# A change to a kernel

A Trainium2 kernel in Tile. Each change is traced through the code before it is run; then its result is given, and at the end why.

## The inputs

From the reference program:

~~~python
D_MODEL = 2048
BATCH = 1
SEQ = 256
DEPTH = 2
GRID_W = 64
CTX_LEN = 256
N_MIXERS = 3
HEAD_DIM = 128
N_HEADS = D_MODEL // HEAD_DIM
N_KV_HEADS = 4
GQA_GROUP = N_HEADS // N_KV_HEADS
Q_BLOCK = 128
ROPE_THETA = 10000.0
D_FF = -(-8 * D_MODEL // (3 * 256)) * 256
HYENA_EMB = 33
HYENA_ORDER = 64
HYENA_FAST_DECAY = 0.3
HYENA_SLOW_DECAY = 1.5
HYENA_TARGET = 1e-2
N_MOD = 6
NORM_EPS = 1e-6
F32 = jnp.float32
kernel_name = 'hybrid_hyena_shortconv_gqa_dit_trunk'
_drawn_inputs = setup_inputs
def setup_inputs(seed: int = 0) -> dict:
    key = jax.random.key(seed)
    n_a = len(range(0, DEPTH, N_MIXERS))
    n_b = len(range(1, DEPTH, N_MIXERS))
    n_c = len(range(2, DEPTH, N_MIXERS))
    keys = iter(jax.random.split(key, 40))
    def nrm(shape, scale):
        return jax.random.normal(next(keys), shape, F32) * scale
    d, f = D_MODEL, D_FF
    qkv_cols = (N_HEADS + 2 * N_KV_HEADS) * HEAD_DIM
    return {
        'x': nrm((BATCH, SEQ, d), 1.0),
        'c': nrm((BATCH, d), 1.0),
        'ctx': nrm((BATCH, CTX_LEN, d), 1.0),
        'c_ctx': nrm((d,), 1.0),
        'norm1_g': 1.0 + nrm((DEPTH, d), 0.02),
        'norm2_g': 1.0 + nrm((DEPTH, d), 0.02),
        'w_mod': nrm((DEPTH, d, N_MOD * d), 0.5 * d ** -0.5),
        'b_mod': nrm((DEPTH, N_MOD * d), 0.02),
        'ffn_w_gate': nrm((DEPTH, d, f), d ** -0.5),
        'ffn_w_up': nrm((DEPTH, d, f), d ** -0.5),
        'ffn_w_down': nrm((DEPTH, f, d), f ** -0.5),
        'hy_w_in': nrm((n_a, d, 3 * d), d ** -0.5),
        'hy_b_in': nrm((n_a, 3 * d), 0.02),
        'hy_short_w': nrm((n_a, 3, 3 * d), 3 ** -0.5),
        'hy_short_b': nrm((n_a, 3 * d), 0.02),
        'hy_f_w1': nrm((n_a, HYENA_EMB, HYENA_ORDER), HYENA_EMB ** -0.5),
        'hy_f_b1': nrm((n_a, HYENA_ORDER), 0.1),
        'hy_f_w2': nrm((n_a, HYENA_ORDER, HYENA_ORDER), HYENA_ORDER ** -0.5),
        'hy_f_b2': nrm((n_a, HYENA_ORDER), 0.1),
        'hy_f_w3': nrm((n_a, HYENA_ORDER, HYENA_ORDER), HYENA_ORDER ** -0.5),
        'hy_f_b3': nrm((n_a, HYENA_ORDER), 0.1),
        'hy_f_w4': nrm((n_a, HYENA_ORDER, 2 * d), 0.01),
        'hy_f_freq': 1.0 + nrm((n_a, HYENA_ORDER), 0.02),
        'hy_skip': nrm((n_a, d), 1.0),
        'hy_w_out': nrm((n_a, d, d), d ** -0.5),
        'hy_b_out': nrm((n_a, d), 0.02),
        'sc_w_in': nrm((n_b, d, 3 * d), d ** -0.5),
        'sc_conv_w': nrm((n_b, 3, d), 3 ** -0.5),
        'sc_w_out': nrm((n_b, d, d), d ** -0.5),
        'at_w_qkv': nrm((n_c, d, qkv_cols), d ** -0.5),
        'at_q_g': 1.0 + nrm((n_c, HEAD_DIM), 0.02),
        'at_k_g': 1.0 + nrm((n_c, HEAD_DIM), 0.02),
        'at_w_o': nrm((n_c, d, d), d ** -0.5),
        'final_g': 1.0 + nrm((d,), 0.02),
    }
def setup_inputs(seed=0):
    import zlib
    import numpy as np
    out = dict(_drawn_inputs(seed))
    spreads = {}
    factors = {'norm1_g': 2.882,
     'norm2_g': 6.739,
     'hy_b_in': 3.446,
     'hy_short_b': 3.93,
     'hy_f_b1': 3.921,
     'hy_f_b2': 3.534,
     'hy_f_b3': 2.883,
     'hy_f_freq': 8.0,
     'hy_b_out': 45.847,
     'final_g': 8.09}
    for name, (base, spread) in spreads.items():
        noise = np.random.default_rng([zlib.crc32(name.encode()), seed]).standard_normal(out[name].shape)
        drawn = base * np.exp(spread * noise) if base else spread * noise
        out[name] = jnp.asarray(drawn.astype(out[name].dtype))
    for name, factor in factors.items():
        out[name] = (out[name] * factor).astype(out[name].dtype)
    return out
~~~

## The kernel

This version passes the check below. Parts that the changes do not touch are left out, as marked.

~~~python
import math
from contextlib import ExitStack, nullcontext
import numpy as np
import concourse.bass as bass
import concourse.tile as tile
from concourse import mybir
from concourse.masks import make_identity
from concourse._compat import with_exitstack
F32 = mybir.dt.float32
F32R = mybir.dt.float32r
I32 = mybir.dt.int32
AF = mybir.ActivationFunctionType
ALU = mybir.AluOpType
P = 128
D = 2048
KT = D // P
T = 256
FF = 5632
NFA, NFB = 24, 20
G = 4
EPS = 1e-6
# ... lines 22 to 38 stand in the diff
PI2_1 = 6.28125
PI2_2 = 0.0019350051879882812
PI2_3 = 2.0 * math.pi - PI2_1 - PI2_2
_VEC = [
    ("n1g", 2 * KT), ("n2g", 2 * KT), ("bmod", 2 * 6 * KT), ("hbin", 3 * KT),
    ("hsw", 9 * KT), ("hsb", 3 * KT), ("hbo", KT), ("scw", 3 * KT), ("fg", KT),
]
NV = sum(n for _, n in _VEC)
VOFF = {}
_o = 0
for _n, _c in _VEC:
# ... lines 50 to 64 stand in the diff
    def urgent(n):
        return tc.high_priority(n) if n else nullcontext()
    def nm(s):
        uid[0] += 1
        return f"{s}_{uid[0]}"
    def S(shape, dt=F32, name="s"):
        return slot.tile(shape, dt, tag="slot", name=nm(name))
    def t1(name="t1", dt=F32):
        return tmp.tile([P, T], dt, tag="t1", name=nm(name))
    def t2(name="t2", dt=F32):
        return tmp.tile([P, 512], dt, tag="t2", name=nm(name), bufs=4)
# ... lines 76 to 99 stand in the diff
    ones = cst.tile([P, P], F32, name="ones")
    nc.vector.memset(ones, 1.0)
    ident = cst.tile([P, P], F32, name="ident")
# ... lines 103 to 110 stand in the diff
    NU = 4
    upad = []
    for i in range(NU):
        u = cst.tile([P, T + 2], F32, name=f"upad{i}")
        nc.gpsimd.memset(u, 0.0)
        upad.append(u)
    ucount = [0]
# ... lines 118 to 120 left out
    macc, mval, msc = {}, {}, {}
    for l in range(2):
        for m in range(6):
            macc[l, m] = cst.tile([P, KT, 2], F32, name=f"macc{l}_{m}")
            mval[l, m] = cst.tile([P, KT], F32, name=f"mval{l}_{m}")
# ... lines 126 to 135 left out
    for kb in range(4):
        for m in (1, 0):
            for kt in range(4 * kb, 4 * kb + 4):
                for h in range(2):
                    fin = (kt == 4 * kb + 3 and h == 1)
                    mod_list.append((0, m, kt, h, (4 * kb, 4 * kb + 4) if fin else None))
    for l, ms in ((0, (2,)), (0, (4, 3)), (0, (5,)), (1, (1, 0)), (1, (2,)), (1, (4, 3)), (1, (5,))):
        for kb in range(4):
# ... lines 144 to 148 left out
    def emit_mods(n):
        for _ in range(n):
            if mod_pos[0] >= len(mod_list):
                return
            l, m, kt, h, fin = mod_list[mod_pos[0]]
            mod_pos[0] += 1
            r = rawp.tile([P, 1024], F32, tag="raw", name=nm("mraw"))
            nc.sync.dma_start(out=r, in_=A["wm"][l, m, kt, h])
            nc.vector.scalar_tensor_tensor(
                out=r, in0=r, scalar=1.0, in1=cb[:, h * 1024:(h + 1) * 1024],
                op0=ALU.mult, op1=ALU.mult, accum_out=macc[l, m][:, kt, h:h + 1])
            if fin:
                mod_finish(l, m, *fin)
    def mods_through(n):
        emit_mods(max(0, n - mod_pos[0]))
    mod_end = {(e[0], e[1], e[2] // 4): i + 1 for i, e in enumerate(mod_list)}
    def need_mods(l, m, kb=3):
        mods_through(mod_end[l, m, kb])
    def split(dst_hi, dst_lo, src):
# ... lines 168 to 186 stand in the diff
        emit_mods(n)
    bg = []
    def flush_bg():
        while bg:
            bg.pop(0)()
    def next_chunk():
        i = spos[0]
        spos[0] += 1
        while semit[0] < min(i + LA + 1, len(stream)):
            emit_chunk(semit[0])
            semit[0] += 1
# ... lines 198 to 221 stand in the diff
        for _ in range(3):
# ... lines 223 to 229 stand in the diff
            for i, c in enumerate(cols):
                nc.tensor.matmul(p[:, h:h + 1], c, ones[:, 0:1], start=(i == 0), stop=(i == len(cols) - 1))
# ... lines 232 to 244 stand in the diff
        def fin(raw=False):
            q = ps("pr")
            nc.tensor.matmul(q[:, 0:T], ones, d, start=True, stop=True)
            if raw:
                return q[:, 0:T]
            r = cst.tile([P, T], F32, tag="rstd", name=nm("rstd"), bufs=1)
            nc.scalar.copy(out=r, in_=q[:, 0:T])
            return r
        return fin
    class Acc:
        def __init__(self):
            self.t = None
        def add(self, x4):
            sq = S([P, 4, T], F32, "sq")
            nc.scalar.activation(out=sq, in_=x4, func=AF.Square)
            h = t2("sqh").rearrange("p (a b) -> p a b", a=2)
            nc.vector.tensor_tensor(out=h, in0=sq[:, 0:2, :], in1=sq[:, 2:4, :], op=ALU.add)
            if self.t is None:
                self.t = S([P, 2, T], F32, "ssacc")
# ... lines 264 to 282 stand in the diff
            kt = 4 * kb + j
# ... lines 284 to 312 stand in the diff
    def load_filter(b):
        w4 = S([P, 512], F32, "w4")
        nc.sync.dma_start(out=w4, in_=A["w4"][b])
        sk = tmp.tile([1, 512], F32, tag="t2", name=nm("skip"), bufs=4)
        nc.sync.dma_start(out=sk, in_=A["hy_skip"][0:1, b * 512:(b + 1) * 512])
        w4t.append(w4)
        skt.append(sk)
    def sin_task(i):
        if i == 0:
            st0["h"] = sin_layer(fw1, zT, 0, L_ORD)
        elif i == 1:
            st0["h"] = sin_layer(fw2, st0["h"], 1, L_ORD)
# ... lines 325 to 331 stand in the diff
    x0 = []
    def load_x(kb):
# ... lines 334 to 352 stand in the diff
        nc.sync.dma_start(out=kdt["kd"], in_=A["k_kd"])
        kdt["dec"] = S([P, 2, 512], F32, "dec")
# ... lines 355 to 367 stand in the diff
        kt = S([P, 2, 512], F32, "Kspec")
        for j in range(2):
# ... lines 370 to 376 stand in the diff
        Kb[b].append(kt)
    def load_m():
        r = rawp.tile([P, 1024], F32, tag="raw", name=nm("draw"))
        nc.sync.dma_start(out=r, in_=A["k_m"])
        split(m_hi, m_lo, r)
    def a_task(kb):
        make_a(acts0, kb, x0[kb], st0["r"], 0, True)
    def seq(*steps):
        for s in steps:
            if isinstance(s, int):
# ... lines 387 to 398 stand in the diff
        a_task(kb)
    segs = []
# ... lines 401 to 407 stand in the diff
    def stage1(g):
        def run():
            pss = four_ps()
            lin(pss, a0, 0, KB1, True, True)
            pt = S([P, 4, T], F32, "part")
            for n in range(G):
                nc.scalar.activation(out=pt[:, n, :], in_=pss[n][:, 0:T], func=AF.Identity, bias=V("hbin", g * 4 + n))
            part[g] = pt
        return run
# ... lines 417 to 422 stand in the diff
        need_mods(0, 0, kb)
        a_task(kb)
    segs.insert(len(segs) - len(s1_groups) // 2 + 1, Seg(lambda: bg.append(lambda: late_act(2))))
    segs.append(Seg(lambda: late_act(3)))
    segs.append(Seg(load_m))
    def conv(u, out_ap, w, b_ap):
        c = t1("cv")
        if b_ap is None:
            nc.scalar.activation(out=c, in_=u[:, 1:T + 1], func=AF.Copy, scale=w(1))
# ... lines 432 to 438 left out
    x1c, x0c, vx, vT, Y, Z0 = {}, {}, {}, {}, {}, {}
    def stage2_part(g, dst, hooks={}):
        def run():
            pss = four_ps()
            lin(pss, a0, KB1, KT, True, True, hooks)
            pt = part.pop(g)
            o = S([P, 4, T], F32, "x1c")
            for n in range(G):
                u = next_upad()
                nc.vector.tensor_tensor(out=u[:, 1:T + 1], in0=pss[n][:, 0:T], in1=pt[:, n, :], op=ALU.add)
                hconv(u, o[:, n, :], g * 4 + n)
                if dst is vx:
                    nc.vector.tensor_tensor(out=o[:, n, :], in0=o[:, n, :], in1=x1c[g - 8][:, n, :], op=ALU.mult)
            dst[g % 4] = o
        return run
# ... lines 454 to 464 stand in the diff
    def seg_T(b):
        def run():
            h, l = S([P, 2, 512], F32R, "vTh"), S([P, 2, 512], F32R, "vTl")
            for t in range(2):
                pt = ps("pT")
                for n in range(G):
                    nc.tensor.transpose(out=pt[:, n * P:(n + 1) * P], in_=vx[b][:, n, t * P:(t + 1) * P], identity=ident)
                split(h[:, t, :], l[:, t, :], pt)
            vT[b] = (h, l)
        return run
    def seg_D(b):
        def run():
            h, l = vT.pop(b)
            U = []
            for f in range(4):
                pu = ps("pU")
                which, j = f // 2, f % 2
                for t in range(2):
                    c0 = which * 512 + t * 256 + j * P
                    wh, wl = m_hi[:, c0:c0 + P], m_lo[:, c0:c0 + P]
# ... lines 485 to 491 left out
            for j in range(2):
                for which in range(2):
                    a, c = t2("ym"), t2("yn")
                    k1, k2 = (Kc, Ks) if which == 0 else (Ks, Kc)
# ... lines 496 to 501 left out
    def seg_I(b):
        def run():
            yh, yl = Y.pop(b)
            z = S([P, 4, T], F32, "z")
            for n in range(G):
                pz = ps("pz")
                o = pz[:, 0:T]
                i = 0
                for which in range(2):
                    for j in range(2):
                        c0 = which * 512 + j * 256
                        mh, ml = m_hi[:, c0:c0 + 256], m_lo[:, c0:c0 + 256]
                        wh = yh[which][:, j, n * P:(n + 1) * P]
                        wl = yl[which][:, j, n * P:(n + 1) * P]
                        nc.tensor.matmul(o, wh, mh, start=(i == 0), stop=False)
                        nc.tensor.matmul(o, wh, ml, start=False, stop=False)
# ... lines 518 to 538 stand in the diff
            xt = S([P, 4, T], F32, "xres")
            nc.sync.dma_start(out=xt, in_=A["xT"][:, 4 * kb:4 * kb + 4, :])
            xres.append(xt)
    def bias_xres(ng):
        need_mods(0, 2, ng)
        gb = cst.tile([P, 4], F32, tag="gb", name=nm("gb"), bufs=2)
        nc.vector.tensor_tensor(out=gb, in0=mval[0, 2][:, 4 * ng:4 * ng + 4], in1=V("hbo", 4 * ng, 4), op=ALU.mult)
        for j in range(4):
            xa = xres[ng][:, j, :]
# ... lines 548 to 557 stand in the diff
            self.l, self.key = l, key
            self.sc, self.sh = (1, 0) if first else (4, 3)
            self.first = first
            self.h, self.lo = {}, {}
            self.done = 0
            self.pts = []
            entries[key] = self
        def prep(self, i):
            l, k0, n = self.l, 3 * i, min(3, KD - 3 * i)
            need_mods(l, self.sh, (k0 + n - 1) // 4)
            f = S([P, 3, XW], F32, "xs")[:, 0:n, :]
            for j in range(n):
                kt = k0 + j
                nc.scalar.activation(out=f[:, j, 0:T], in_=xres[kt // 4][:, kt % 4, :], func=AF.Copy,
                                     scale=msc[l, self.sc][:, kt:kt + 1])
            nc.vector.tensor_copy(out=f[:, :, T:XW],
                                  in_=mval[l, self.sh][:, k0:k0 + n].unsqueeze(2).to_broadcast([P, n, XW - T]))
            self.h[i], self.lo[i] = S([P, 3, XW], F32R, "xsh")[:, 0:n, :], S([P, 3, XW], F32R, "xsl")[:, 0:n, :]
            split(self.h[i], self.lo[i], f)
        def after(self, ng):
            while 3 * self.done < KD and PREP <= ng:
# ... lines 579 to 598 stand in the diff
            if i == 0:
                hooks = {HS: self.stats}
            else:
                hooks = {HR: self.stats2}
                for j, kb in enumerate(order[:3 - HR]):
                    hooks[HR + 1 + j] = lambda kb=kb: self.act(kb)
            lin(pss, self.rhs, 0, KD, True, True, hooks, XW)
# ... lines 606 to 608 left out
            pt = S([P, 4, T], F32, "pt")
# ... lines 610 to 618 left out
    def plain_part(rhs, k1):
        pss = four_ps()
        lin(pss, rhs, 0, k1, True, True)
        pt = S([P, 4, T], F32, "pt")
        for n in range(G):
            nc.scalar.copy(out=pt[:, n, :], in_=pss[n][:, 0:T])
        return pt, None
    def combine(o, acc, pc, n):
        pt, col = pc
        if col is None:
            nc.vector.tensor_tensor(out=o, in0=acc, in1=pt[:, n, :], op=ALU.add)
        else:
# ... lines 631 to 645 stand in the diff
            entries[key].after(ng)
        if key == "fin" and ng < 3:
            bg.append(lambda: final_scale(ng))
    def wout_seg(name, ng, ks, rhs, l, gate, key, nk, box, mods):
        k0, k1 = ks
# ... lines 651 to 664 stand in the diff
    segs.append(w0(0, (0, 12)))
    segs.append(Seg(seg_I(3)))
    segs.append(w0(0, (12, 16)))
    for ng in range(1, 4):
        segs.append(w0(ng, (0, 16)))
    def ffn(l, key_in, key_out, mods, mods0, nsplit):
        H, part2 = {}, {}
        en = Entry(l, False, key_in)
        def gu_part(g):
            def run():
                part2[g] = en.group(g, (0, 1) if nsplit > 2 else (2, 3, 0, 1)) if g < 2 else plain_part(en.get, KD)
            return Seg(run, [A["wgu"][l, g, c] for c in range(KD // 2)], mods0 if g > 1 else 0.0)
        def gu(g, k0):
            def run():
                if nsplit > 2 and g == 0:
# ... lines 680 to 700 stand in the diff
        f0 = 0
        for ph, nf in enumerate((NFA, NFB)):
# ... lines 703 to 717 stand in the diff
    ffn(0, "n2_0", "n1_1", MF0, MA, NSPLIT)
    e1 = Entry(1, True, "n1_1")
    gcS, cvS, Z1, psc = {}, {}, {}, {}
    def sc_part(i):
        def run():
            psc[i] = e1.group(i, (2, 3, 0, 1))
        return Seg(run, [A["sw_in"][(4, 8)[i], c] for c in range(KD // 2)], 0.0)
    segs.append(sc_part(0))
    segs.append(sc_part(1))
    def sc_seg(kind, b):
# ... lines 728 to 767 stand in the diff
    ffn(1, "n2_1", "fin", 0.2, 0.0, 2)
    def final_scale(kb):
        for j in range(4):
            xa = xres[kb][:, j, :]
# ... lines 772 to 778 stand in the diff
                nc.vector.tensor_tensor(out=o, in0=xres[kb][:, 2 * c:2 * c + 2, :],
                                        in1=r.unsqueeze(1).to_broadcast([P, 2, T]), op=ALU.mult)
# ... lines 781 to 788 stand in the diff
def _chunks(w):
    k, n = w.shape
    return np.ascontiguousarray(
        w.reshape(k // 256, 2, P, n // 512, 512).transpose(3, 0, 2, 1, 4)).reshape(n // 512, k // 256, P, 1024)
def _cols(v):
    return np.ascontiguousarray(v.reshape(-1, P).T)
def _shape_constants():
# ... lines 796 to 799 left out
    fb = np.linspace(1e-4, bands - 1, bands).astype(f32)[None, :]
# ... lines 801 to 807 left out
    dcol = np.exp(-t.astype(np.float64) * step * 512.0 * np.arange(4)[None, :]).astype(f32)
# ... lines 809 to 812 left out
    kd = np.concatenate([pack(np.cos(np.outer(lag, th))), pack(np.sin(np.outer(lag, th)))], axis=1)
# ... lines 814 to 821 left out
def kernel(**inputs):
# ... lines 823 to 825 left out
    arr = {
# ... lines 827 to 841 left out
        "wgu": np.stack([
            _chunks(np.stack([I["ffn_w_gate"][l].reshape(D, FF // 256, 256),
                              I["ffn_w_up"][l].reshape(D, FF // 256, 256)], axis=2).reshape(D, 2 * FF))
            for l in range(2)]),
        "wd": np.stack([_chunks(I["ffn_w_down"][l]) for l in range(2)]),
        "w4": np.ascontiguousarray(I["hy_f_w4"][0].reshape(L_ORD, 2, 4, 512).transpose(2, 1, 0, 3)).reshape(4, P, 512),
    }
    for k in ("hy_f_w1", "hy_f_w2", "hy_skip"):
        arr[k] = np.ascontiguousarray(I[k])
    arr.update(_shape_constants())
    nc = bacc.Bacc("TRN2", target_bir_lowering=False, num_devices=1)
# ... lines 853 to 859 stand in the diff
    return np.ascontiguousarray(got.transpose(2, 1, 0).reshape(1, T, D))
~~~

## The check

Each version is built for the chip and then run in the instruction-level simulator with its race detector on. The run must end, and the outputs must be finite and agree with the reference within bounds. A version can fail by a data race, a semaphore race, a deadlock, NaN or inf, wrong values, a read of memory that it has not written, or a refusal by the build. The simulator fills memory that was never written with NaN and refuses most reads of bytes that still belong to an earlier tile. Tile gives a tile its slot at its first write; tiles of one tag take their slots in the order in which the code first writes them, while other ready work may be reordered; a deadlock over slots is found when the kernel is built.

## Change 1, to the kernel above

~~~diff
--- before.py
+++ after.py
@@ -22,17 +22,17 @@
 L_EMB = 33
 L_ORD = 64
 KB1 = 8
+NLO = 4
 KD = 8
 NSPLIT = 10
-HM = 0.6
-HMO = 0.8
+HM = 0.5
+HMO = 1.0
 PREP = 2
-MF0, MA, ML1 = 0.57, 0.9, 0.66
+NX0 = 0
+MF0, MA, ML1 = 0.58, 0.9, 0.6
 HP = 0
 HS, HR = 2, 1
 HT, HD, HI = 1, 1, 4
-NAT = 0
-NATZ = 0
 XW = T + 2
 RSQRT_MAGIC = float(0x5F3759DF)
 ROUND_MAGIC = 12582912.0
@@ -50,15 +50,15 @@
     VOFF[_n] = _o
     _o += _c
 class Seg:
-    def __init__(self, fn, chunks=(), mods=0.0, native=0):
-        self.fn, self.chunks, self.mods, self.native = fn, list(chunks), mods, native
+    def __init__(self, fn, chunks=(), mods=0.0):
+        self.fn, self.chunks, self.mods = fn, list(chunks), mods
 @with_exitstack
 def trunk_kernel(ctx: ExitStack, tc: tile.TileContext, A, out):
     nc = tc.nc
     cst = ctx.enter_context(tc.tile_pool(name="cst", bufs=1))
     rawp = ctx.enter_context(tc.tile_pool(name="rawp", bufs=7))
-    hilo = ctx.enter_context(tc.tile_pool(name="hilo", bufs=3))
-    slot = ctx.enter_context(tc.tile_pool(name="slot", bufs=29))
+    hilo = ctx.enter_context(tc.tile_pool(name="hilo", bufs=4))
+    slot = ctx.enter_context(tc.tile_pool(name="slot", bufs=28))
     tmp = ctx.enter_context(tc.tile_pool(name="tmp", bufs=6))
     psp = ctx.enter_context(tc.tile_pool(name="psp", bufs=8, space=bass.MemoryType.PSUM))
     uid = [0]
@@ -76,24 +76,28 @@
     def ps(name="ps"):
         return psp.tile([P, 512], F32, tag="ps", name=nm(name))
     crow = []
-    for i in range(2):
-        r = S([1, 1024], F32, "crow")
-        nc.sync.dma_start(out=r, in_=A["c"][:, i * 1024:(i + 1) * 1024])
-        crow.append(r)
-    zT = cst.tile([L_EMB, T], F32, name="zT")
+    def load_c():
+        for i in range(2):
+            r = S([1, 1024], F32, "crow")
+            nc.sync.dma_start(out=r, in_=A["c"][:, i * 1024:(i + 1) * 1024])
+            crow.append(r)
+    fpar, fhid = S([P, 1024], F32, "fpar"), S([P, 1024], F32, "fhid")
+    zT = fpar[0:L_EMB, 0:T]
+    fw1 = fpar[0:L_EMB, 256:256 + L_ORD]
+    fw2 = fpar[0:L_ORD, 384:384 + L_ORD]
+    fw3 = fpar[0:L_ORD, 512:512 + P]
+    fcol = cst.tile([P, 4], F32, name="fcol")
     nc.sync.dma_start(out=zT, in_=A["k_zT"])
-    fw1 = cst.tile([L_EMB, L_ORD], F32, name="fw1")
     nc.sync.dma_start(out=fw1, in_=A["hy_f_w1"][0])
-    fcol = cst.tile([P, 4], F32, name="fcol")
     nc.sync.dma_start(out=fcol, in_=A["f_cols"])
-    fw2 = cst.tile([L_ORD, L_ORD], F32, name="fw2")
+    load_c()
     nc.sync.dma_start(out=fw2, in_=A["hy_f_w2"][0])
-    fw3 = cst.tile([L_ORD, P], F32, name="fw3")
     nc.sync.dma_start(out=fw3, in_=A["f_w3x2"])
     vec = cst.tile([P, NV], F32, name="vec")
-    nc.sync.dma_start(out=vec, in_=A["vecs"])
     dcol = cst.tile([P, 2, 4], F32, name="dcol")
-    nc.sync.dma_start(out=dcol, in_=A["k_dcol"])
+    def load_cols():
+        nc.sync.dma_start(out=dcol, in_=A["k_dcol"])
+        nc.sync.dma_start(out=vec, in_=A["vecs"])
     def V(name, i=0, n=1):
         o = VOFF[name] + i
         return vec[:, o:o + n]
@@ -103,8 +107,10 @@
     make_identity(nc, ident)
     epsc = cst.tile([P, 1], F32, name="epsc")
     nc.vector.memset(epsc, EPS)
+    fb = cst.tile([P, 3], F32, name="fb")
+    nc.vector.tensor_scalar(out=fb, in0=fcol[:, 0:3], scalar1=fcol[:, 3:4], scalar2=None, op0=ALU.mult)
     cb = cst.tile([P, D], F32, name="cb")
-    for i in range(4):
+    def c_task(i):
         pc = ps("pc")
         nc.tensor.matmul(pc, ones[0:1, :], crow[i // 2][:, (i % 2) * 512:(i % 2 + 1) * 512], start=True, stop=True)
         nc.scalar.activation(out=cb[:, i * 512:(i + 1) * 512], in_=pc, func=AF.Silu)
@@ -168,19 +174,16 @@
         nc.scalar.copy(out=dst_hi, in_=src)
         nc.vector.tensor_tensor(out=dst_lo, in0=src, in1=dst_hi.bitcast(F32), op=ALU.subtract)
     stream, spos, semit, ready = [], [0], [0], {}
-    LA = 2
+    LA = 3
     credit = [0.0]
     def emit_chunk(i):
-        ap, mods, native = stream[i]
+        ap, mods = stream[i]
         r = rawp.tile([P, 1024], F32, tag="raw", name=nm("wraw"))
         nc.sync.dma_start(out=r, in_=ap)
-        if native:
-            ready[i] = (r, None)
-        else:
-            hi = hilo.tile([P, 1024], F32R, tag="hi", name=nm("whi"))
-            lo = hilo.tile([P, 1024], F32R, tag="lo", name=nm("wlo"))
-            split(hi, lo, r)
-            ready[i] = (hi, lo)
+        hi = hilo.tile([P, 1024], F32R, tag="hi", name=nm("whi"))
+        lo = hilo.tile([P, 1024], F32R, tag="lo", name=nm("wlo"), bufs=NLO)
+        split(hi, lo, r)
+        ready[i] = (hi, lo)
         credit[0] += mods
         n = int(credit[0])
         credit[0] -= n
@@ -198,24 +201,24 @@
         if bg:
             bg.pop(0)()
         return ready.pop(i)
-    def lin(pss, rhs, k0, k1, start, stop, hooks={}, w=T):
+    def lin(pss, rhs, k0, k1, start, stop, hooks={}, w=T, wide=False):
         for kc in range(k0, k1, 2):
             hi, lo = next_chunk()
             if (kc - k0) // 2 in hooks:
                 hooks[(kc - k0) // 2]()
             for kk in range(2):
-                xh, xl = rhs(kc + kk)
+                xh, xl, both = rhs(kc + kk)
                 for n in range(G):
                     o = pss[n][:, 0:w]
                     c0 = kk * 512 + n * P
                     st = start and kc == k0 and kk == 0
                     sp = stop and kc + 2 >= k1 and kk == 1
-                    if lo is None:
-                        nc.tensor.matmul(o, hi[:, c0:c0 + P], xh, start=st, stop=sp)
-                        continue
                     wh, wl = hi[:, c0:c0 + P], lo[:, c0:c0 + P]
-                    nc.tensor.matmul(o, wh, xh, start=st, stop=False)
-                    nc.tensor.matmul(o, wh, xl, start=False, stop=False)
+                    if wide:
+                        nc.tensor.matmul(pss[n], wh, both, start=st, stop=False)
+                    else:
+                        nc.tensor.matmul(o, wh, xh, start=st, stop=False)
+                        nc.tensor.matmul(o, wh, xl, start=False, stop=False)
                     nc.tensor.matmul(o, wl, xh, start=False, stop=sp)
     def rsqrt_steps(v, y, a, b):
         nc.vector.tensor_scalar(out=y.bitcast(I32), in0=v.bitcast(I32), scalar1=-0.5, scalar2=RSQRT_MAGIC, op0=ALU.mult, op1=ALU.add)
@@ -223,7 +226,15 @@
             nc.vector.tensor_tensor(out=a, in0=y, in1=y, op=ALU.mult)
             nc.vector.scalar_tensor_tensor(out=b, in0=a, scalar=-0.5, in1=v, op0=ALU.mult, op1=ALU.mult)
             nc.vector.scalar_tensor_tensor(out=y, in0=b, scalar=1.5, in1=y, op0=ALU.add, op1=ALU.mult)
-    def rstd_from(parts):
+    def rsqrt_pool(v, y, a, b):
+        g = nc.gpsimd
+        g.tensor_scalar(out=y.bitcast(I32), in0=v.bitcast(I32), scalar1=-0.5, scalar2=RSQRT_MAGIC, op0=ALU.mult, op1=ALU.add)
+        for _ in range(3):
+            g.tensor_tensor(out=a, in0=y, in1=y, op=ALU.mult)
+            g.tensor_tensor(out=b, in0=a, in1=v, op=ALU.mult)
+            g.tensor_scalar(out=a, in0=b, scalar1=-0.5, scalar2=1.5, op0=ALU.mult, op1=ALU.add)
+            g.tensor_tensor(out=y, in0=y, in1=a, op=ALU.mult)
+    def rstd_from(parts, tail):
         p = ps("pss")
         for h in range(2):
             cols = [t[:, j, h * P:(h + 1) * P] for t in parts for j in range(t.shape[1])]
@@ -232,13 +243,7 @@
         rs = cst.tile([P, 4, 2], F32, tag="rs", name=nm("rs"), bufs=2)
         v, y, a, b = rs[:, 0, :], rs[:, 1, :], rs[:, 2, :], rs[:, 3, :]
         nc.scalar.activation(out=v, in_=p[:, 0:2], func=AF.Identity, scale=1.0 / D, bias=epsc)
-        g = nc.gpsimd
-        g.tensor_scalar(out=y.bitcast(I32), in0=v.bitcast(I32), scalar1=-0.5, scalar2=RSQRT_MAGIC, op0=ALU.mult, op1=ALU.add)
-        for _ in range(3):
-            g.tensor_tensor(out=a, in0=y, in1=y, op=ALU.mult)
-            g.tensor_tensor(out=b, in0=a, in1=v, op=ALU.mult)
-            g.tensor_scalar(out=a, in0=b, scalar1=-0.5, scalar2=1.5, op0=ALU.mult, op1=ALU.add)
-            g.tensor_tensor(out=y, in0=y, in1=a, op=ALU.mult)
+        (rsqrt_steps if tail else rsqrt_pool)(v, y, a, b)
         d = t1("rdiag")
         for h in range(2):
             nc.scalar.activation(out=d[:, h * P:(h + 1) * P], in_=ident, func=AF.Copy, scale=y[:, h:h + 1])
@@ -264,19 +269,20 @@
                 nc.vector.tensor_copy(out=self.t, in_=h)
             else:
                 nc.vector.tensor_tensor(out=self.t, in0=self.t, in1=h, op=ALU.add)
-        def rstd(self):
-            return rstd_from([self.t])
-    def act_tiles(nat=0):
-        n = (KT - nat + 3) // 4
-        hs = [S([P, 4, T], F32R, "ah") for _ in range(n)]
-        ls = [S([P, 4, T], F32R, "al") for _ in range(n)]
-        full = {}
-        if nat:
-            t = S([P, 4, T], F32, "af")
-            full = {KT - nat + i: t[:, i, :] for i in range(nat)}
-        return hs, ls, full
-    def getter(hs, ls, full):
-        return lambda k: (full[k], None) if k in full else (hs[k // 4][:, k % 4, :], ls[k // 4][:, k % 4, :])
+        def rstd(self, tail=False):
+            return rstd_from([self.t], tail)
+    def pairs(n, name):
+        ts = [S([P, 2, 2, T], F32R, name) for _ in range(n // 2)]
+        def get(k):
+            t = ts[k // 2]
+            return t[:, k % 2, 0, :], t[:, k % 2, 1, :], t[:, k % 2, :, :].rearrange("p a b -> p (a b)")
+        get.ts = ts
+        return get
+    def fold(p, o):
+        b = t1("fb")
+        nc.scalar.copy(out=b, in_=p[:, T:2 * T])
+        nc.vector.tensor_tensor(out=o, in0=p[:, 0:T], in1=b, op=ALU.add)
+        return o
     def make_a(acts, kb, xt, rstd, l, first):
         sc, sh = (1, 0) if first else (4, 3)
         for j in range(4):
@@ -284,29 +290,26 @@
             u = t1("an")
             nc.vector.scalar_tensor_tensor(out=u, in0=xt[:, j, :], scalar=msc[l, sc][:, kt:kt + 1], in1=rstd,
                                            op0=ALU.mult, op1=ALU.mult)
-            if kt in acts[2]:
-                nc.scalar.activation(out=acts[2][kt], in_=u, func=AF.Identity, bias=mval[l, sh][:, kt:kt + 1])
-                continue
-            hi = acts[0][kb][:, j, :]
+            hi, lo, _ = acts(kt)
             nc.scalar.activation(out=hi, in_=u, func=AF.Identity, bias=mval[l, sh][:, kt:kt + 1])
-            nc.vector.scalar_tensor_tensor(out=acts[1][kb][:, j, :], in0=u, scalar=mval[l, sh][:, kt:kt + 1],
+            nc.vector.scalar_tensor_tensor(out=lo, in0=u, scalar=mval[l, sh][:, kt:kt + 1],
                                            in1=hi.bitcast(F32), op0=ALU.add, op1=ALU.subtract)
     def sin_layer(w, rhs, bcol, n):
         p = ps("pf")
         nc.tensor.matmul(p[:n, :T], w, rhs, start=True, stop=True)
         y = tmp.tile([n, T], F32, tag="t1", name=nm("fy"))
-        nc.vector.tensor_scalar(out=y, in0=p[:n, :T], scalar1=fcol[:n, bcol:bcol + 1], scalar2=fcol[:n, 3:4],
-                                op0=ALU.add, op1=ALU.mult)
+        g = nc.vector
+        g.tensor_scalar(out=y, in0=p[:n, :T], scalar1=fcol[:n, 3:4], scalar2=fb[:n, bcol:bcol + 1], op0=ALU.mult, op1=ALU.add)
         k = tmp.tile([n, T], F32, tag="t1", name=nm("fk"))
-        nc.vector.tensor_scalar(out=k, in0=y, scalar1=1.0 / (2 * math.pi), scalar2=ROUND_MAGIC, op0=ALU.mult, op1=ALU.add)
-        nc.vector.tensor_scalar(out=k, in0=k, scalar1=-ROUND_MAGIC, scalar2=None, op0=ALU.add)
+        g.tensor_scalar(out=k, in0=y, scalar1=1.0 / (2 * math.pi), scalar2=ROUND_MAGIC, op0=ALU.mult, op1=ALU.add)
+        g.tensor_scalar(out=k, in0=k, scalar1=-ROUND_MAGIC, scalar2=None, op0=ALU.add)
         for c in (PI2_1, PI2_2, PI2_3):
-            nc.vector.scalar_tensor_tensor(out=y, in0=k, scalar=-c, in1=y, op0=ALU.mult, op1=ALU.add)
-        nc.vector.tensor_scalar(out=y, in0=y, scalar1=3.1415925, scalar2=-3.1415925, op0=ALU.min, op1=ALU.max)
-        h = cst.tile([n, T], F32, tag=f"fh{n}", name=nm("fh"), bufs=1)
+            g.scalar_tensor_tensor(out=y, in0=k, scalar=-c, in1=y, op0=ALU.mult, op1=ALU.add)
+        g.tensor_scalar(out=y, in0=y, scalar1=3.1415925, scalar2=-3.1415925, op0=ALU.min, op1=ALU.max)
+        h = fhid[0:n, bcol * T:(bcol + 1) * T]
         nc.scalar.activation(out=h, in_=y, func=AF.Sin)
         return h
-    acts0 = act_tiles(NAT)
+    acts0 = pairs(KT, "ax")
     m_hi, m_lo = S([P, 1024], F32R, "mh"), S([P, 1024], F32R, "ml")
     Kb, w4t, skt = [], [], []
     st0 = {}
@@ -325,7 +328,7 @@
         else:
             h = sin_layer(fw3, st0["h"], 2, P)
             nc.gpsimd.memset(h[L_ORD:P, 0:1], 0.0)
-            hn = cst.tile([P, T], F32, name="hneg")
+            hn = fhid[:, 3 * T:4 * T]
             nc.scalar.copy(out=hn[0:L_ORD, :], in_=h[0:L_ORD, :])
             nc.scalar.activation(out=hn[L_ORD:P, :], in_=h[L_ORD:P, :], func=AF.Copy, scale=-1.0)
             st0["hs"] = (h, hn)
@@ -334,19 +337,19 @@
         xt = S([P, 4, T], F32, "xin")
         nc.sync.dma_start(out=xt, in_=A["xT"][:, 4 * kb:4 * kb + 4, :])
         x0.append(xt)
+    sq0 = []
     def sq_task(kb):
-        if kb == 0:
-            st0["pss"] = ps("pss0")
         sq = S([P, 4, T], F32, "sq0")
         nc.scalar.activation(out=sq, in_=x0[kb], func=AF.Square)
-        for j in range(4):
-            nc.tensor.matmul(st0["pss"][:, 0:T], ones, sq[:, j, :], start=(kb == 0 and j == 0), stop=(kb == 3 and j == 3))
+        sq0.append(sq)
+        if kb:
+            nc.gpsimd.tensor_tensor(out=sq0[0], in0=sq0[0], in1=sq, op=ALU.add)
     def rstd_task():
-        v = S([P, T], F32, "rv")
-        y = cst.tile([P, T], F32, tag="rstd", name=nm("rstd"), bufs=1)
-        nc.vector.tensor_scalar(out=v, in0=st0["pss"][:, 0:T], scalar1=1.0 / D, scalar2=EPS, op0=ALU.mult, op1=ALU.add)
-        rsqrt_steps(v, y, S([P, T], F32, "ra"), S([P, T], F32, "rb"))
-        st0["r"] = y
+        h = t2("sqh").rearrange("p (a b) -> p a b", a=2)
+        nc.vector.tensor_tensor(out=h, in0=sq0[0][:, 0:2, :], in1=sq0[0][:, 2:4, :], op=ALU.add)
+        st0["fin"] = rstd_from([h], False)
+    def rfin_task():
+        st0["r"] = st0["fin"]()
     kdt = {}
     def load_k():
         kdt["kd"] = S([P, 1024], F32, "kd")
@@ -355,13 +358,13 @@
         nc.sync.dma_start(out=kdt["dec"], in_=A["k_decay"])
     def kfil_task(b, t):
         if t == 0:
-            st0["k"] = [S([P, 2, 512], F32, "kfil") for _ in range(2)]
+            st0["k", b] = [S([P, 2, 512], F32, "kfil") for _ in range(2)]
         for which in range(2):
             p = ps("pkf")
             nc.tensor.matmul(p, st0["hs"][which][:, t * P:(t + 1) * P], w4t[b], start=True, stop=True)
-            c = st0["k"][which][:, t, :]
-            nc.vector.scalar_tensor_tensor(out=c, in0=p, scalar=dcol[:, t, b:b + 1], in1=kdt["dec"][:, t, :],
-                                           op0=ALU.mult, op1=ALU.mult)
+            c = st0["k", b][which][:, t, :]
+            nc.scalar.activation(out=c, in_=p, func=AF.Copy, scale=dcol[:, t, b:b + 1])
+            (nc.gpsimd if which else nc.vector).tensor_tensor(out=c, in0=c, in1=kdt["dec"][:, t, :], op=ALU.mult)
             if which == 0 and t == 0:
                 nc.gpsimd.tensor_tensor(out=c[0:1, :], in0=c[0:1, :], in1=skt[b], op=ALU.add)
     def kspec_task(b, which):
@@ -370,7 +373,7 @@
             pk = ps("pk")
             for t in range(2):
                 c0 = which * 512 + t * 256 + j * P
-                nc.tensor.matmul(pk, kdt["kd"][:, c0:c0 + P], st0["k"][which][:, t, :], start=(t == 0), stop=(t == 1))
+                nc.tensor.matmul(pk, kdt["kd"][:, c0:c0 + P], st0["k", b][which][:, t, :], start=(t == 0), stop=(t == 1))
             nc.scalar.activation(out=kt[:, j, :], in_=pk, func=AF.Copy, scale=1.0 / T)
         if which == 0:
             Kb.append([])
@@ -387,12 +390,14 @@
                 emit_mods(s)
             else:
                 s[0](*s[1:])
-    seq((load_x, 0), 2, (sin_task, 0), (load_x, 1), 1, (sin_task, 1), (load_x, 2), (load_filter, 0), 1,
-        (sin_task, 2), (load_k,), (load_x, 3), 1, (sq_task, 0), 1, (kfil_task, 0, 0), (sq_task, 1), 1, (kfil_task, 0, 1),
-        (sq_task, 2), (load_filter, 1), 1, (kspec_task, 0, 0), 1, (kspec_task, 0, 1), (sq_task, 3), 1,
-        (kfil_task, 1, 0), 2, (kfil_task, 1, 1), (load_filter, 2), 1, (rstd_task,), (kspec_task, 1, 0), 2, (kspec_task, 1, 1), 2,
-        (kfil_task, 2, 0), 2, (kfil_task, 2, 1), (load_filter, 3), 1, (kspec_task, 2, 0), 2, (kspec_task, 2, 1), 2,
-        (kfil_task, 3, 0), (a_task, 0), 1, (kfil_task, 3, 1), 2, (kspec_task, 3, 0), 2, (kspec_task, 3, 1))
+    seq((load_x, 0), (load_x, 1), (load_x, 2), (load_x, 3), (load_filter, 0), (load_k,), (load_cols,),
+        (sin_task, 0), (sq_task, 0), (sin_task, 1), (sq_task, 1), (sin_task, 2), (sq_task, 2), (sq_task, 3),
+        (c_task, 0), (c_task, 1), (c_task, 2), (c_task, 3), 1, (load_filter, 1), 1, (load_filter, 2),
+        (kfil_task, 0, 0), 1, (kfil_task, 0, 1), 1, (kfil_task, 1, 0), 1, (kfil_task, 1, 1), 1,
+        (kspec_task, 0, 0), 1, (kspec_task, 0, 1), 1, (load_filter, 3),
+        (kfil_task, 2, 0), 1, (rstd_task,), 1, (kfil_task, 2, 1), 1, (kspec_task, 1, 0), 2, (rfin_task,), (kspec_task, 1, 1), 2,
+        (kfil_task, 3, 0), 1, (a_task, 0), (kfil_task, 3, 1), 2, (kspec_task, 2, 0), 3, (kspec_task, 2, 1), 3,
+        (kspec_task, 3, 0), 2, (kspec_task, 3, 1))
     mods_through(32)
     rstd0 = st0["r"]
     for kb in range(1, KB1 // 4):
@@ -401,7 +406,7 @@
     X = {}
     def four_ps():
         return [ps() for _ in range(G)]
-    a0 = getter(*acts0)
+    a0 = acts0
     part = {}
     def win_chunks(g, c0, c1):
         return [A["hw_in"][g, c] for c in range(c0, c1)]
@@ -417,6 +422,7 @@
     s1_groups = []
     for b in range(4):
         s1_groups += [4 + b, 8 + b]
+    s1_groups += range(NX0)
     for g in s1_groups:
         segs.append(Seg(stage1(g), win_chunks(g, 0, KB1 // 2), mods=8.0 / len(s1_groups)))
     def late_act(kb):
@@ -454,11 +460,15 @@
     def stage2_x0(g, hooks={}):
         def run():
             pss = four_ps()
-            lin(pss, a0, 0, KT, True, True, hooks)
+            lin(pss, a0, KB1 if g < NX0 else 0, KT, True, True, hooks)
+            pt = part.pop(g, None)
             o = S([P, 4, T], F32, "x0c")
             for n in range(G):
                 u = next_upad()
-                nc.scalar.activation(out=u[:, 1:T + 1], in_=pss[n][:, 0:T], func=AF.Identity, bias=V("hbin", g * 4 + n))
+                if pt is not None:
+                    nc.vector.tensor_tensor(out=u[:, 1:T + 1], in0=pss[n][:, 0:T], in1=pt[:, n, :], op=ALU.add)
+                else:
+                    nc.scalar.activation(out=u[:, 1:T + 1], in_=pss[n][:, 0:T], func=AF.Identity, bias=V("hbin", g * 4 + n))
                 hconv(u, o[:, n, :], g * 4 + n)
             x0c[g] = o
         return run
@@ -518,21 +528,20 @@
                         nc.tensor.matmul(o, wl, mh, start=False, stop=(i == 3))
                         i += 1
                 nc.vector.tensor_tensor(out=z[:, n, :], in0=o, in1=x0c[b][:, n, :], op=ALU.mult)
-            zh, zl = S([P, 4, T], F32R, "zh"), S([P, 4, T], F32R, "zl")
-            m = G - (NATZ if b == 3 else 0)
-            if m:
-                split(zh[:, 0:m, :], zl[:, 0:m, :], z[:, 0:m, :])
-            Z0[b] = (zh, zl, z)
+            zp = pairs(4, "zx")
+            for i in range(2):
+                split(zp.ts[i][:, :, 0, :], zp.ts[i][:, :, 1, :], z[:, 2 * i:2 * i + 2, :])
+            Z0[b] = zp
         return run
     for b in range(4):
         hx1 = {HT: seg_T(b - 1)} if b else {}
         hv = {HD: seg_D(b - 1)} if b else {}
-        hx0 = {HI: seg_I(b - 1)} if b else {}
+        hx0 = {(min(HI, 3) if b < NX0 else HI): seg_I(b - 1)} if b else {}
         if b == 3:
             hx0[1], hx0[6] = seg_T(3), seg_D(3)
         segs.append(Seg(stage2_part(4 + b, x1c, hx1), win_chunks(4 + b, KB1 // 2, KT // 2), mods=HM))
         segs.append(Seg(stage2_part(8 + b, vx, hv), win_chunks(8 + b, KB1 // 2, KT // 2), mods=HM))
-        segs.append(Seg(stage2_x0(b, hx0), win_chunks(b, 0, KT // 2), mods=HM))
+        segs.append(Seg(stage2_x0(b, hx0), win_chunks(b, KB1 // 2 if b < NX0 else 0, KT // 2), mods=HM))
     xres = []
     def load_xres():
         for kb in range(4):
@@ -548,10 +557,7 @@
             nc.scalar.activation(out=xa, in_=xa, func=AF.Identity, bias=gb[:, j:j + 1])
     segs.append(Seg(load_xres))
     def z0(k):
-        zh, zl, z = Z0[k // 4]
-        if k >= KT - NATZ:
-            return z[:, k % 4, :], None
-        return zh[:, k % 4, :], zl[:, k % 4, :]
+        return Z0[k // 4](k % 4)
     acc_box, entries = {}, {}
     class Entry:
         def __init__(self, l, first, key):
@@ -579,20 +585,20 @@
                 bg.append(lambda i=self.done: self.prep(i))
                 self.done += 1
         def rhs(self, k):
-            return self.h[k // 3][:, k % 3, :], self.lo[k // 3][:, k % 3, :]
+            return self.h[k // 3][:, k % 3, :], self.lo[k // 3][:, k % 3, :], None
         def stats(self):
             with urgent(HP):
                 self.fin = acc_box[self.key].rstd()
         def stats2(self):
             with urgent(HP):
                 self.r = self.fin()
-            self.acts = act_tiles()
+            self.acts = pairs(KT, "ax")
         def act(self, kb, hp=0):
             need_mods(self.l, self.sh, kb)
             with urgent(hp):
                 make_a(self.acts, kb, xres[kb], self.r, self.l, self.first)
         def get(self, k):
-            return getter(*self.acts)(k)
+            return self.acts(k)
         def group(self, i, order):
             flush_bg()
             pss = four_ps()
@@ -631,15 +637,16 @@
             nc.vector.scalar_tensor_tensor(out=o, in0=acc, scalar=col[:, n:n + 1], in1=pt[:, n, :],
                                            op0=ALU.add, op1=ALU.add)
         return o
-    def resid(pss, ng, l, gate, key):
+    def resid(pss, ng, l, gate, key, wide):
         with urgent(HP if ng == 3 and key is not None else 0):
-            resid_now(pss, ng, l, gate, key)
-    def resid_now(pss, ng, l, gate, key):
+            resid_now(pss, ng, l, gate, key, wide)
+    def resid_now(pss, ng, l, gate, key, wide):
         for n in range(G):
             kt = ng * 4 + n
             xa = xres[kt // 4][:, kt % 4, :]
-            nc.vector.scalar_tensor_tensor(out=xa, in0=pss[n][:, 0:T], scalar=mval[l, gate][:, kt:kt + 1], in1=xa,
-                                           op0=ALU.mult, op1=ALU.add)
+            for c in range(2 if wide else 1):
+                nc.vector.scalar_tensor_tensor(out=xa, in0=pss[n][:, c * T:(c + 1) * T], scalar=mval[l, gate][:, kt:kt + 1],
+                                               in1=xa, op0=ALU.mult, op1=ALU.add)
         if key is not None:
             acc_box.setdefault(key, Acc()).add(xres[ng])
         if key in entries:
@@ -651,14 +658,13 @@
         def run():
             if k0 == 0:
                 box[ng] = four_ps()
-            lin(box[ng], rhs, k0, k1, k0 == 0, k1 == nk)
+            lin(box[ng], rhs, k0, k1, k0 == 0, k1 == nk, wide=(l == 1))
             if k1 == nk:
                 need_mods(l, gate, ng)
                 if key == "n2_0":
                     bias_xres(ng)
-                resid(box.pop(ng), ng, l, gate, key)
-        return Seg(run, [A[name][ng, c] for c in range(k0 // 2, k1 // 2)], mods,
-                   NATZ // 2 if name == "hw_out" and k1 == nk else 0)
+                resid(box.pop(ng), ng, l, gate, key, l == 1)
+        return Seg(run, [A[name][ng, c] for c in range(k0 // 2, k1 // 2)], mods)
     box0 = {}
     def w0(ng, ks):
         return wout_seg("hw_out", ng, ks, z0, 0, 2, "n2_0", KT, box0, HMO)
@@ -680,21 +686,21 @@
                     en.act(2)
                     en.act(3)
                 pss = four_ps()
-                lin(pss, en.get, k0, KT, True, True)
-                if g % 2 == 0:
-                    H[g // 2] = (S([P, 4, T], F32R, "hh"), S([P, 4, T], F32R, "hl"))
-                hh, hl = H[g // 2]
-                c = (g % 2) * 2
+                wide = k0 == 0
+                lin(pss, en.get, k0, KT, True, True, wide=wide)
+                H[g] = pairs(2, "hx")
                 ht = t2("ht")
-                v = [p[:, 0:T] for p in pss]
                 if k0:
                     pc = part2.pop(g)
-                    v = [combine(t1("cg"), v[n], pc, n) for n in range(G)]
+                    v = [combine(t1("cg"), pss[n][:, 0:T], pc, n) for n in range(G)]
+                else:
+                    v = [fold(pss[n], t1("cg")) for n in range(G)]
                 for j in range(2):
                     sg = t1("sg")
                     nc.scalar.activation(out=sg, in_=v[j], func=AF.Silu)
                     nc.vector.tensor_tensor(out=ht[:, j * T:(j + 1) * T], in0=v[2 + j], in1=sg, op=ALU.mult)
-                split(hh[:, c:c + 2, :], hl[:, c:c + 2, :], ht.rearrange("p (a b) -> p a b", a=2))
+                hx = H[g].ts[0]
+                split(hx[:, :, 0, :], hx[:, :, 1, :], ht.rearrange("p (a b) -> p a b", a=2))
             return Seg(run, [A["wgu"][l, g, c] for c in range(k0 // 2, KT // 2)], mods)
         for g in range(nsplit):
             segs.append(gu_part(g))
@@ -703,15 +709,13 @@
             for g in range(f0 // 2, (f0 + nf) // 2):
                 segs.append(gu(g, KD if g < nsplit else 0))
             def h(k, f0=f0):
-                k += f0
-                hh, hl = H[k // 4]
-                return hh[:, k % 4, :], hl[:, k % 4, :]
+                return H[(k + f0) // 2](k % 2)
             for ng in range(4):
                 def run(ng=ng, h=h, nf=nf, ph=ph):
                     pss = four_ps()
-                    lin(pss, h, 0, nf, True, True)
+                    lin(pss, h, 0, nf, True, True, wide=True)
                     need_mods(l, 5, ng)
-                    resid(pss, ng, l, 5, key_out if ph == 1 else None)
+                    resid(pss, ng, l, 5, key_out if ph == 1 else None, True)
                 segs.append(Seg(run, [A["wd"][l, ng, c] for c in range(f0 // 2, (f0 + nf) // 2)],
                                 mods if ng < 3 or ph == 0 else 0.0))
             f0 += nf
@@ -728,40 +732,43 @@
         k0 = KD if kind != "gb" and b == 0 else 0
         def run():
             pss = four_ps()
-            lin(pss, e1.get, k0, KT, True, True)
+            wide = k0 == 0
+            lin(pss, e1.get, k0, KT, True, True, wide=wide)
             if kind == "gc":
                 o = S([P, 4, T], F32, "gc")
                 for n in range(G):
                     if k0:
                         combine(o[:, n, :], pss[n][:, 0:T], psc[0], n)
                     else:
-                        nc.scalar.copy(out=o[:, n, :], in_=pss[n][:, 0:T])
+                        fold(pss[n], o[:, n, :])
                 gcS[b] = o
             elif kind == "xv":
                 o = S([P, 4, T], F32, "cvS")
                 for n in range(G):
                     u = next_upad()
-                    v = pss[n][:, 0:T]
+                    v = t1("cx")
                     if k0:
-                        v = combine(t1("cx"), v, psc[1], n)
+                        combine(v, pss[n][:, 0:T], psc[1], n)
+                    else:
+                        fold(pss[n], v)
                     nc.vector.tensor_tensor(out=u[:, 1:T + 1], in0=v, in1=gcS[b][:, n, :], op=ALU.mult)
                     conv(u, o[:, n, :], lambda j, n=n: V("scw", j * KT + b * 4 + n), None)
                 cvS[b] = o
             else:
-                zh, zl = S([P, 4, T], F32R, "zh"), S([P, 4, T], F32R, "zl")
+                zp = pairs(4, "zx")
                 z = cvS[b]
                 for n in range(G):
-                    nc.vector.tensor_tensor(out=z[:, n, :], in0=pss[n][:, 0:T], in1=z[:, n, :], op=ALU.mult)
-                split(zh, zl, z)
-                Z1[b] = (zh, zl)
+                    nc.vector.tensor_tensor(out=z[:, n, :], in0=fold(pss[n], t1("cz")), in1=z[:, n, :], op=ALU.mult)
+                for i in range(2):
+                    split(zp.ts[i][:, :, 0, :], zp.ts[i][:, :, 1, :], z[:, 2 * i:2 * i + 2, :])
+                Z1[b] = zp
         g = {"gb": 0, "gc": 4, "xv": 8}[kind] + b
         return Seg(run, [A["sw_in"][g, c] for c in range(k0 // 2, KT // 2)], ML1)
     for b in range(4):
         for kind in ("gc", "xv", "gb"):
             segs.append(sc_seg(kind, b))
     def z1(k):
-        zh, zl = Z1[k // 4]
-        return zh[:, k % 4, :], zl[:, k % 4, :]
+        return Z1[k // 4](k % 4)
     box1 = {}
     for ng in range(4):
         segs.append(wout_seg("sw_out", ng, (0, 16), z1, 1, 2, "n2_1", KT, box1, ML1 if ng < 3 else 0.0))
@@ -772,7 +779,7 @@
             nc.scalar.activation(out=xa, in_=xa, func=AF.Copy, scale=V("fg", kb * 4 + j))
     def final():
         final_scale(3)
-        r = acc_box["fin"].rstd()(raw=True)
+        r = acc_box["fin"].rstd(tail=True)(raw=True)
         for kb in range(4):
             for c in range(2):
                 o = S([P, 2, T], F32, "fo")
@@ -781,8 +788,8 @@
                 nc.sync.dma_start(out=out[:, 4 * kb + 2 * c:4 * kb + 2 * c + 2, :], in_=o)
     segs.append(Seg(final))
     for s in segs:
-        for i, ap in enumerate(s.chunks):
-            stream.append((ap, s.mods, i >= len(s.chunks) - s.native))
+        for ap in s.chunks:
+            stream.append((ap, s.mods))
     for s in segs:
         s.fn()
     assert spos[0] == len(stream) and mod_pos[0] == len(mod_list), (spos, len(stream), mod_pos, len(mod_list))
@@ -853,7 +860,7 @@
     A = {k: nc.dram_tensor(f"in_{k}", v.shape, mybir.dt.from_np(v.dtype), kind="ExternalInput").ap()
          for k, v in arr.items()}
     out = nc.dram_tensor("out_0", (P, KT, T), F32, kind="ExternalOutput").ap()
-    with tile.TileContext(nc) as tc:
+    with tile.TileContext(nc, schedule_with_timeline_sim=True) as tc:
         trunk_kernel(tc, A, out)
     r = run_bass_kernel_spmd(nc, [{f"in_{k}": v for k, v in arr.items()}], core_ids=[0])
     got = r.results[0]["out_0"]
~~~

### Trace

1. Hunks in diff order:
- Constants: `NLO`, `NX0 = 0`, mods fractions; `Seg` loses `native`.
- Pools: `hilo` 3 to 4, `slot` 29 to 28.
- Prelude: filter parameters move into slot tiles `fpar` and `fhid`; `load_c`, `load_cols`, `c_task` are deferred; `fb` is new.
- `emit_chunk`/`lin`: `LA = 3`, a `wide` matmul over a whole 512-column bank.
- `rstd_from` gets `tail`; `act_tiles` becomes `pairs`; `fold` is new.
- `sin_layer`, `sq_task`, `rstd_task`, `kfil_task`, and the `seq` order change.
- Stage 2, `Z0`, `resid`, the ffn `H`, `sc_seg` and the final segment follow; the timeline scheduler flag is added.

2. SBUF bytes per partition. `hilo` has two tags of 4096 B, one more buffer each: +8192. `slot` loses 4096. The removed constants are `zT` 1024, `fw1` 256, `fw2` 256, `fw3` 512, `fh64` 1024, `fh128` 1024, `hneg` 1024, together 5120. `fb` adds 12 before padding. The net is about 1 KiB less than the passing kernel.

3. Who writes the new views first? `zT = fpar[0:33, 0:256]`, `fw1` columns 256:320, `fw2` 384:448 and `fw3` 512:640 are disjoint, and each has its DMA. `fhid` receives layer 0 at 0:256, layer 1 at 256:512, layer 2 at 512:768 and `hn` at 768:1024. Layers 0 and 1 write and are read on 64 partitions only. `hn` is written on rows 0:64 and 64:128. `fb` reads `fcol` after its DMA. No unwritten byte is read.

4. Are `vec`, `dcol` and `cb` written before use? In `seq`, `(load_cols,)` precedes every `kfil_task`, and all four `c_task` calls precede the first integer, hence the first `emit_mods`. Lines 118 to 120 and 126 to 135 are left out, but the printed uses of `V` are in later calls.

5. `a_task(0)` needs mods (0,1) and (0,0) for `kb` 0: 2·4·2 = 16 entries. The integers before it sum 1,2,3,…,11 up to `(kspec_task, 1, 0)`, then 13, 15 and 16 after `(kfil_task, 3, 0)`. Exactly 16, and entry 16 carries `fin`. `rfin_task` stands before it. The order holds with no spare.

6. Tag `t2` has four buffers. Skips 0, 1 and 2 are loaded; `kfil_task(0,0)` and `(1,0)` consume two before skip 3. `sqh` in `rstd_task` follows `(kfil_task, 2, 0)`, so at most two are held. That closes.

7. `LA = 3`: `next_chunk` at i emits up to i+3, four live chunks, against four `hi` and four `lo`. Chunk i+4 is emitted only at i+1, after chunk i's matmuls are in the code. No cycle there.

8. Do 28 slots suffice? At the end of stage 1: 8 `Kspec`, 8 `ax`, 2 m tiles and 8 `part` make 26. In b=1, `seg_T(0)` with `x1c` 4 and 8 already gone: 18 + 6 parts + `x0c` + `vx` = 26, plus two vT = 28, then `vx` is released; `x1c` 5 makes 28 and releases a part.

9. `seg_D(0)` runs inside `stage2_part(9)`: 18 fixed + 5 parts + `x0c` + `x1c` = 25 after vT is released. If Y takes four slots (`yh[which]`, `yl[which]`; those lines are left out), the fourth would be number 29. Can anything be released without it? The loop is j outside, which inside, so `Kspec` 0 is still needed at j=1. But `part` 9 is read by `out=u[:, 1:T + 1], in0=pss[n][:, 0:T], in1=pt[:, n, :]`, and `NU = 4` gives a separate `u` for each of four n. These four reads need only the remaining `lin` matmuls, whose PSUM tiles are already written, and no new slot. They free `part` 9, so the fourth Y tile finds a slot: 28 is enough provided that other ready work goes ahead, as the scheduler allows. This is the tightest point.

10. Later peaks: `seg_D(1)` holds 6+8+2+3+2+1+1 = 23, plus 4 = 27. In ffn: `xres` 4, `ax` 8, ten `part2` = 22; each `H[g]` takes one and returns one, reaching 24 at g=11. While entry `e1` prepares: H 10, `xres` 4, 7 xs tiles and the accumulator stay below 28.

11. `wide`: `both` is one contiguous 512-column view, hi then lo, so `nc.tensor.matmul(pss[n], wh, both, start=st, stop=False)` writes wh·xh at 0:256 and wh·xl at 256:512 of one bank. Then `wl, xh` adds into 0:256 without a start. The Trainium skill's page on PSUM states that the first matmul clears the whole bank's written bits and that `last_mm` has no observable effect on hardware, so on the chip columns 256:512, which the matmul with `stop` does not write, still hold their sum. Each n has its own bank. 512 fp32 columns fit one bank.

12. Do all wide results get both halves added? `wide` is set for ffn `gu` with `k0 == 0`, read by `fold`; for the down projection, read by `resid(..., True)`; for `l == 1` wout, read by `resid` with `l == 1`; for `sc_seg` with `k0 == 0`, read by `fold` in gc, xv and gb. Where `k0` is KD, `wide` is false and `combine` reads 0:T. `Entry.rhs` returns None for `both`, and its `lin` is not wide. `z0` returns three items and runs narrow.

13. `fold` legality: ScalarE copies one PSUM half to SBUF, and VectorE adds one PSUM input to one SBUF input. Both engines read one bank, which could be a collision; Tile orders two engines on one bank. The Trainium skill's VectorE and PSUM pages allow one PSUM tensor input. Tag `t1` has six: four `cg`, one `fb`, one `sg` in turn.

14. Indices: `H[(k + f0) // 2](k % 2)` with f0 = 24 reaches 12 to 21. `split` into `ts[0][:, :, 0, :]` takes [P,2,256] from `ht`. `zp.ts[i]` covers n = 2i, 2i+1, and `Z0[k // 4](k % 4)` reads the same places.

15. GpSimd operands: `rsqrt_pool`, the square sums and the decay product touch SBUF only. The PSUM read of `p` in `kfil_task` is on ScalarE. The Vector Newton steps for `tail` are the function the old `rstd_task` used, on a narrower tile. `sin_layer` computes p·f + b·f, the same value but for rounding.

16. Forecast: no fault follows from the printed lines. The riskiest changes are the 28 slots in step 9, closed by the four `u` writes releasing `part`, and the wide accumulation, closed by the whole-bank start. A pass is expected, with a slot deadlock as the residual risk.

Verdict before the run: it passes the check (chance of passing: 77 in 100).

### Result

The version passed the check.

## Why change 1 passed

A near version read memory that it had not written, or went out of bounds:

~~~text
RuntimeError: Attempt to read data for sbuf tensor cb_98 (id: 17) accessed memory that's uninitialized
~~~

From that version to this one:

~~~diff
--- before.py
+++ after.py
@@ -391,7 +391,7 @@
             else:
                 s[0](*s[1:])
-    seq((load_x, 0), (load_x, 1), (load_x, 2), (load_x, 3), (load_filter, 0), (load_k,), 1, (load_cols,),
+    seq((load_x, 0), (load_x, 1), (load_x, 2), (load_x, 3), (load_filter, 0), (load_k,), (load_cols,),
         (sin_task, 0), (sq_task, 0), (sin_task, 1), (sq_task, 1), (sin_task, 2), (sq_task, 2), (sq_task, 3),
-        (c_task, 0), (c_task, 1), (c_task, 2), (c_task, 3), (load_filter, 1), 1, (load_filter, 2),
+        (c_task, 0), (c_task, 1), (c_task, 2), (c_task, 3), 1, (load_filter, 1), 1, (load_filter, 2),
         (kfil_task, 0, 0), 1, (kfil_task, 0, 1), 1, (kfil_task, 1, 0), 1, (kfil_task, 1, 1), 1,
         (kspec_task, 0, 0), 1, (kspec_task, 0, 1), 1, (load_filter, 3),
~~~

The place that could most easily break is the new order of `seq`. Before the change the loop over `cb` ran inline in the prelude, ahead of any `emit_mods`. The change turns it into `c_task(i)`, called from `seq`.

In `seq` an integer calls `emit_mods`. Its first entry has h = 0 and reads `cb[:, h * 1024:(h + 1) * 1024]`, columns 0 to 1023; the second reads 1024 to 2047. Each `c_task` writes 512 columns, so all four must stand before two entries are emitted, and tasks 0 and 1 before the first.

The printed `seq` has `(c_task, 3), 1`: its first integer follows all four writers. The near version has `(load_k,), 1, (load_cols,)`, so one multiply is emitted before any `c_task`. Its message names `cb_98` as uninitialized, which fits that read. The other differing place only adds the moved `1` after `(c_task, 3)`, leaving the total equal.

The deciding rule comes from the code: the writer must be called before the reader, since no earlier write exists to depend on. The message confirms it. What the near version would compute on a chip is not run.

The trace in hindsight. Step 4 decided it: "all four `c_task` calls precede the first integer, hence the first `emit_mods`". That is the very line that separates the two versions, though step 16 ranks other places as riskiest. Step 5's sixteen entries recount correctly, as do step 2's bytes. Step 9 rests on left-out lines: the order in which `seg_D` writes its Y tiles is not printed, so its count of 29 is conditional. The result settles that the build found slots with 28 buffers and that the outputs built on the wide sums agree with the reference within bounds in the simulator; a chip run is not run.

To carry over. When inline setup becomes a task in an ordered list, find every list item that reads its output, including items that read only through a helper such as an integer calling `emit_mods`, and check that the writers come first.
